# A change to a kernel

A Trainium2 kernel in raw Bass. Each change is traced through the code before it is run; then its result is given, and at the end why.

## The inputs

From the reference program:

~~~python
D_MODEL = 1024
BATCH = 1
SEQ = 512
DEPTH = 2
DEC_BATCH = 8
DEC_SEQ = 8
PAST_LEN = 4096
PAGE_SIZE = 128
CONV_WIDTH = 512
CONV_K = 3
RET_HEADS = 4
RET_DK = 128
RET_DV = 256
RET_QK_WIDTH = RET_HEADS * RET_DK
RET_V_WIDTH = RET_HEADS * RET_DV
RET_CHUNK = 128
MEM_LEN = 256
MEM_HEADS = 4
MEM_HEAD_DIM = 128
MEM_WIDTH = MEM_HEADS * MEM_HEAD_DIM
N_BRANCH = 3
D_FF = 4 * D_MODEL
ROPE_BASE = 10000.0
LN_EPS = 1e-5
GN_EPS = 1e-6
DEEPNORM_ALPHA = (2 * DEPTH) ** 0.25
DEEPNORM_BETA = (8 * DEPTH) ** -0.25
SPLITS = (CONV_WIDTH, CONV_WIDTH, CONV_WIDTH, RET_QK_WIDTH, RET_QK_WIDTH,
          RET_V_WIDTH, RET_V_WIDTH, MEM_WIDTH, N_BRANCH * D_MODEL)
IN_WIDTH = sum(SPLITS)
kernel_name = "hybrid_conv_retention_memory_deepnorm_step"
_drawn_inputs = setup_inputs
def setup_inputs(seed: int = 0) -> dict:
    key = jax.random.key(seed)
    ks = jax.random.split(key, 24)
    f32 = jnp.float32
    nrm = lambda k, shape, scale: jax.random.normal(k, shape, f32) * scale
    return {
        "x_prompt": nrm(ks[0], (BATCH, SEQ, D_MODEL), 1.0),
        "x_sample": nrm(ks[1], (DEC_BATCH, DEC_SEQ, D_MODEL), 1.0),
        "cache_mem_k": nrm(ks[2], (DEPTH, DEC_BATCH, MEM_LEN, MEM_HEADS, MEM_HEAD_DIM), 1.0),
        "cache_mem_v": nrm(ks[3], (DEPTH, DEC_BATCH, MEM_LEN, MEM_HEADS, MEM_HEAD_DIM), 1.0),
        "state_conv": nrm(ks[4], (DEPTH, DEC_BATCH, CONV_K - 1, CONV_WIDTH), 1.0),
        "state_ret": nrm(ks[5], (DEPTH, DEC_BATCH, RET_HEADS, RET_DK, RET_DV), RET_DK ** -0.5),
        "mem_prompt": nrm(ks[6], (BATCH, MEM_LEN, D_MODEL), 1.0),
        "w_in": nrm(ks[7], (DEPTH, D_MODEL, IN_WIDTH), D_MODEL ** -0.5),
        "b_gate": nrm(ks[8], (DEPTH, N_BRANCH * D_MODEL), 0.02),
        "conv_w": nrm(ks[9], (DEPTH, CONV_K, CONV_WIDTH), CONV_K ** -0.5),
        "ret_gn_g": 1.0 + nrm(ks[10], (DEPTH, RET_V_WIDTH), 0.02),
        "w_conv_out": nrm(ks[11], (DEPTH, CONV_WIDTH, D_MODEL), CONV_WIDTH ** -0.5),
        "w_ret_out": nrm(ks[12], (DEPTH, RET_V_WIDTH, D_MODEL), RET_V_WIDTH ** -0.5),
        "w_mem_out": nrm(ks[13], (DEPTH, MEM_WIDTH, D_MODEL), MEM_WIDTH ** -0.5),
        "w_out": nrm(ks[14], (DEPTH, D_MODEL, D_MODEL), DEEPNORM_BETA * D_MODEL ** -0.5),
        "w_mem_kv": nrm(ks[15], (DEPTH, D_MODEL, 2 * MEM_WIDTH), D_MODEL ** -0.5),
        "ln1_g": 1.0 + nrm(ks[16], (DEPTH, D_MODEL), 0.02),
        "ln1_b": nrm(ks[17], (DEPTH, D_MODEL), 0.02),
        "w_up": nrm(ks[18], (DEPTH, D_MODEL, D_FF), D_MODEL ** -0.5),
        "w_down": nrm(ks[19], (DEPTH, D_FF, D_MODEL), DEEPNORM_BETA * D_FF ** -0.5),
        "ln2_g": 1.0 + nrm(ks[20], (DEPTH, D_MODEL), 0.02),
        "ln2_b": nrm(ks[21], (DEPTH, D_MODEL), 0.02),
    }
def setup_inputs(seed=0):
    import zlib
    import numpy as np
    out = dict(_drawn_inputs(seed))
    spreads = {}
    factors = {'b_gate': 8.0, 'ret_gn_g': 8.0}
    for name, (base, spread) in spreads.items():
        noise = np.random.default_rng([zlib.crc32(name.encode()), seed]).standard_normal(out[name].shape)
        drawn = base * np.exp(spread * noise) if base else spread * noise
        out[name] = __import__('jax').numpy.asarray(drawn.astype(out[name].dtype))
    for name, factor in factors.items():
        out[name] = (out[name] * factor).astype(out[name].dtype)
    return out
~~~

## The kernel

This version passes the check below. Parts that the changes do not touch are left out, as marked.

~~~python
import numpy as np
import concourse.bass as bass
from concourse import mybir
F32 = mybir.dt.float32
F32R = mybir.dt.float32r
ALU = mybir.AluOpType
ACT = mybir.ActivationFunctionType
AX = mybir.AxisListType
DEPTH = 2
D = 1024
SEQ, NB, TS = 512, 8, 8
NS = NB * TS
N = NS + SEQ
HALF = N // 2
P = 128
KT = D // P
CW, H, DK, DV, ML = 512, 4, 128, 256, 256
# ... lines 18 to 27 left out
C_CB, C_CC, C_CH, C_RQ, C_MQ, C_GATE = 0, 512, 1024, 1536, 4608, 5120
T_RQK, T_RV, T_RG, T_RO, T_KV, T_MQ, T_CC, T_CH, T_CB = 0, 8, 16, 24, 40, 48, 52, 56, 60
T_AM, T_WO, T_FF, TILES = 64, 96, 104, 168
STATE_RING = 6
SEVEN = ((0, 0), (1, 0), (None, 1), (None, 2), (1, 1), (None, 3), (None, 4))
GRP = NB // 2
GT = GRP * TS
# ... lines 35 to 37 left out
RING = 4
PIECE = KT * P
K_COS = 0
K_SIN = K_COS + N
K_DMP = K_SIN + N
K_DMS = K_DMP + H * P
K_QDP = K_DMS + H * NS
K_QDS = K_QDP + H * P
K_KDP = K_QDS + H * NS
K_KDS = K_KDP + H
K_ID = K_KDS + H * GRP
K_MEAN = K_ID + P
# ... lines 50 to 56 stand in the diff
    SIDE[2] += [("o", _c), ("ot", _c)]
    SIDE[3] += [("o", _c), ("ot", _c)]
SIDE[0] += [("sc", "s")] + [("kvs", _i) for _i in range(NB)]
SIDE[1] += [("kt", "s")] + [("kvs", _i) for _i in range(NB)]
SIDE[2] += [("o", "s"), ("ot", "s")]
for _h in range(H):
    for _b in (0, 1):
        SIDE[2 * (_h % 2) + _b] += [("qk", _h), ("pt", _h)] + [("pv", _h)] * (_b == 0)
SIDE[0] += [("pt", "s"), ("vt", "s")]
SIDE[1] += [("pv", "s")]
SIDE[3] += [("qk", "s")]
for _x in range(2):
    SIDE[0] += [("shift", _x), ("mean", _x)]
    SIDE[1] += [("shift", _x), ("mean", _x)]
    SIDE[2] += [("sq", _x)]
    SIDE[3] += [("sq", _x)]
def use(l, bank, tag):
    return l * len(SIDE[bank]) + SIDE[bank].index(tag) + 1
def layers(nc, xT, memT, kT_cache, v_cache, conv_state, ret_state, w_in, w_conv_out, w_ret_out,
# ... lines 76 to 85 left out
    stage = place("stage", [P, 2, KT, 2 * P], F32)
    w_hi = place("w_hi", [P, RING, PIECE], F32R)
    w_lo = place("w_lo", [P, RING, PIECE], F32R)
    x_hi = place("x_hi", [P, KT, N], F32R)
    x_lo = place("x_lo", [P, KT, N], F32R)
# ... lines 91 to 100 left out
    x_short = place("x_short", [P, KT, 2 * NS], F32R, a_r)
# ... lines 102 to 105 left out
    S = place("S", [P, H, DV], F32, a_r + 8192)
# ... lines 107 to 122 left out
    v_low = place("v_low", [NS, H * DV], F32, a_r + 4 * 4 * N)
# ... lines 124 to 176 left out
    def const3(first, a, b, p=P):
# ... lines 178 to 187 left out
    gp = nc.alloc_psum_tensor("gp", [P, 4, 512], F32)
    qb = nc.alloc_psum_tensor("qb", [P, 4, 512], F32)
    def pair(par):
        return gp[:, 2 * par:2 * par + 2, 0:HALF]
    COLS = (slice(0, HALF), slice(HALF, N))
# ... lines 193 to 195 left out
    split_done = sem("split_done")
    tile_done = sem("tile_done")
    pair_free = [sem(f"pair_free{i}") for i in range(2)]
    stage_full = [sem(f"stage_full{i}") for i in range(2)]
    hi_done = sem("hi_done")
    split_begun = sem("split_begun")
    side_full = [sem(f"side_full{i}") for i in range(4)]
    side_free = [sem(f"side_free{i}") for i in range(4)]
    dve_step = sem("dve_step")
    table_in, vec_in, hist_in, mem_in = (sem(n) for n in ("table_in", "vec_in", "hist_in", "mem_in"))
# ... lines 206 to 212 left out
    values_done = sem("values_done")
# ... lines 214 to 227 left out
    v_ready = sem("v_ready")
    v_low_in = sem("v_low_in")
# ... lines 230 to 258 left out
    km_out, st_out, tail_out, y_out = sem("km_out"), sem("st_out"), sem("tail_out"), sem("y_out")
    def filled(eng, l, bank, tag):
        eng.wait_ge(side_full[bank], use(l, bank, tag))
    def drained(eng, l, bank, tag):
        eng.wait_ge(side_free[bank], use(l, bank, tag) + 1)
    def tile_is_done(eng, l, t):
        eng.wait_ge(tile_done, l * TILES + t + 1 + RING)
    def pair_no(l, g, p):
        return (l * 3 + g - 1) * 4 + p
    def square_of(h, k):
        if h == 1 and k >= 6:
            return var[:, COLS[1]] if k == 6 else sq_more[:, :]
# ... lines 271 to 276 stand in the diff
        t = T_FF + 16 * g + 2 * p
        eng.wait_ge(stage_full[p % 2], l * (TILES * 4) + (t - t % 4) * 4 + 16)
    def seven_free(eng, l, g, p, n):
        if p == 0:
            tile_is_done(eng, l, T_FF + 16 * g - 4 + n // 2)
        else:
            eng.wait_ge(prod_done, 7 * pair_no(l, g, p - 1) + n + 1)
    def t_sum(i):
        return qb[:, i, :].rearrange("p (k c) -> p k c", k=4)
    def relu_of(p):
        return (relu, relu_odd)[p % 2]
    block_cm = nc.Block()
# ... lines 289 to 301 stand in the diff
        for q in range(KT):
            rows = slice(q % 4 * 2 * P, (q % 4 + 1) * 2 * P)
            src = w_in[0:1, rows, C_RQ + q // 4 * 2 * P:C_RQ + (q // 4 + 1) * 2 * P]
            sp.dma_start(stage[:, q // 4, q % 4 * 2:q % 4 * 2 + 2, :],
                         src.rearrange("l (k p) c -> p (l k) c", p=P)).then_inc(first_in[q], 16)
        for p in range(KT // 2):
            sp.dma_start(**x_pair(1, p)).then_inc(x_in[1][p], 16)
        sp.dma_start(table_sb[:, 0:K_DMP], table[:, 0:K_DMP]).then_inc(rope_in, 16)
        four(0, 4 + T_RQK, w_in, 512 + C_RQ)
# ... lines 311 to 317 stand in the diff
            for j in range(2):
                four(l, j * 4 + T_KV, w_mem_kv, j * 512)
            four(l, T_MQ, w_in, C_MQ)
            four(l, T_CC, w_in, C_CC)
            for j in range(2):
                four(l, j * 4 + T_CH, w_in, j * (C_CB - C_CH) + C_CH)
            for br, w in ((0, w_conv_out), (1, w_mem_out)):
                for j in range(4):
                    load(l, j * 4 + T_AM + 16 * br, 0,
                         w_in[bass.ds(l, 1), :, bass.ds(j * 2 * P + C_GATE + 2 * D * br, 2 * P)])
                    load(l, j * 4 + T_AM + 16 * br + 2, 1, w[bass.ds(l, 1), :, bass.ds(j * 2 * P, 2 * P)])
            for j in range(2):
                four(l, j * 4 + T_WO, w_out, j * 512)
            for g in range(4):
                for j in range(2):
                    four(l, g * 16 + j * 4 + T_FF, w_up, g * D + j * 512)
                for j in range(2):
                    four(l, g * 16 + j * 4 + T_FF + 8, w_down, j * 512, bass.ds(g * D, D))
        for h in range(2):
            for k in range(KT):
                sp.wait_ge(y_ready[h], k + 1)
                sp.dma_start(yT[k * P:(k + 1) * P, COLS[h]], y[:, k, COLS[h]]).then_inc(y_out, 16)
        sp.wait_ge(y_out, 32 * KT)
        sp.wait_ge(km_out, 32 * DEPTH)
        sp.wait_ge(st_out, 16 * DEPTH)
        sp.wait_ge(tail_out, 16 * DEPTH)
        for i in range(STATE_RING):
            sp.wait_ge(s_out_done[i], 16 * state_loads(i) * DEPTH)
    @block.gpsimd
    def _(pool):
        pool.sem_inc(split_done, RING)
        def split_four(l, first, rows=(KT, KT), high_made=False, behind=None):
            n = l * TILES + first
            for s in range(RING):
                if behind is None:
                    pool.wait_ge(tile_done, n + s + 1)
                else:
                    pool.wait_ge(prod_done, 7 * behind[1] + min(2 * s + 2, 7))
                    if s == 1:
                        for i in (1, 0):
                            hidden_low(l, behind[0], 2, i)
                if s % 2 == 0 and not high_made:
                    pool.wait_ge(stage_full[s // 2], l * (TILES * 4) + first * 4 + 16)
                pool.sem_inc(split_begun, 1)
                nk = rows[s // 2]
                raw = stage[:, s // 2, 0:nk, (s % 2) * P:(s % 2 + 1) * P]
                hi, lo = (w[:, s, 0:nk * P].rearrange("p (k c) -> p k c", k=nk) for w in (w_hi, w_lo))
                if not high_made:
                    nc.gpsimd.tensor_scalar(hi, raw, 1.0, 1.0, ALU.mult, ALU.mult).then_inc(hi_done, 1)
                pool.wait_ge(hi_done, n + s + 1)
                for k in range(0, nk, 2):
# ... lines 369 to 374 stand in the diff
            raw = quarter(p, *SEVEN[n])
            hi, lo = seven_slot(w_hi, n), seven_slot(w_lo, n)
            pool.wait_ge(raw_high, 3 * q + i + 1)
            for k in (0, 2):
                ins = nc.gpsimd.tensor_tensor(lo[:, k:k + 2, :], raw[:, k:k + 2, :], hi[:, k:k + 2, :].bitcast(F32),
                                              ALU.subtract)
            ins.then_inc(raw_split, 1)
        def hidden_low(l, g, p, i):
            pool.wait_ge(act_high, 2 * pair_no(l, g, p) + 2 - i)
# ... lines 384 to 391 stand in the diff
                split_four(l, it * RING + T_MQ)
            with pool.Fori(0, (T_WO - T_AM) // RING) as it:
                split_four(l, it * RING + T_AM, rows=(KT, KT // 2))
            split_four(l, T_WO)
            split_four(l, T_WO + 4)
            split_four(l, T_FF, high_made=True)
            with pool.Fori(1, 4) as it:
                split_four(l, it * RING + T_FF)
            for g in range(1, 4):
                for p in range(4):
                    raw_low(l, g, p, 0)
# ... lines 403 to 410 left out
                    pool.sem_inc(hi_done, 2)
                    pool.sem_inc(split_done, 2)
# ... lines 413 to 416 left out
        for q in range(KT):
            pool.wait_ge(first_hi, q + 1)
            for k in (q % 4 * 2, q % 4 * 2 + 1):
                hi, lo = (w[:, q // 4 * 2:q // 4 * 2 + 2, k * P:(k + 1) * P] for w in (w_hi, w_lo))
# ... lines 421 to 423 left out
            if q % 4 == 3:
                pool.wait_ge(first_split, q + 1)
                pool.sem_inc(stage_full[q // 4], 16)
                pool.sem_inc(hi_done, 2)
                pool.sem_inc(split_done, 2)
# ... lines 429 to 431 left out
        for k in range(LAST_BY_POOL, KT):
            nc.gpsimd.tensor_tensor(r[:, k, COLS[1]], r[:, k, COLS[1]], racc[:, COLS[1]],
                                    ALU.subtract).then_inc(last_centred, 1)
    @block.tensor
    def _(pe):
        mm = nc.tensor.matmul
        pe.sem_inc(tile_done, RING)
        def product(l, t, half_t, i, hi, lo, nk=KT, wait_k=None, within=None):
            pe.wait_ge(split_done, l * TILES + t + 1 + RING)
            pe.wait_ge(pair_free[i % 2], l * (TILES // 2) + half_t + 1)
            n, last = 0, None
            for k in range(nk):
                if wait_k is not None:
# ... lines 445 to 452 left out
            last.then_inc(tile_done, 1)
        def half_product(l, t, part):
            i = t % 2
            if part == 0:
                pe.wait_ge(split_done, l * TILES + t + 1 + RING)
                pe.wait_ge(pair_free[i], l * (TILES // 2) + t // 2 + 1)
# ... lines 459 to 464 left out
            if part == 1:
                last.then_inc(tile_done, 1)
# ... lines 467 to 472 left out
        def may_start_a(l, t, j):
            pe.wait_ge(split_done, l * TILES + t + j + 1 + RING)
            pe.wait_ge(pair_free[j // 2], l * (TILES // 2) + t // 2 + 1)
# ... lines 476 to 500 left out
        def four_b(l, t, bank_free):
            for j in range(2):
                pe.wait_ge(bank_free, l * 4 + j + 1)
            for k in range(KT):
                pe.wait_ge(x_ready[1], x_count(l, t) + k + 1)
                for j in range(2):
                    last = half_rows(j, 1, *X, [k])
                    if k == KT - 1:
                        last.then_inc(tile_done, 1)
            for j in (2, 3):
                pe.wait_ge(bank_free, l * 4 + j + 1)
                half_rows(j, 1, *X, range(KT)).then_inc(tile_done, 1)
        def x_count(l, t):
            return l * 16 + (8 if t >= T_FF else 0)
        def closing_four(l, t, x, hi, lo):
            for j in range(4):
                may_start_a(l, t, j)
                half_rows(j, 0, hi, lo, range(KT)).then_inc(half_done, 1)
            for j in range(4):
# ... lines 520 to 524 left out
                last.then_inc(tile_done, 1)
        def tiles_of(buf, first=None):
# ... lines 527 to 534 left out
        def take(l, bank, tag):
            pe.wait_ge(side_free[bank], use(l, bank, tag))
        def f32(out, lhsT, rhs, start=True, stop=True, shared=False):
            return mm(out, lhsT, rhs, start=start, stop=stop, **({"skip_group_check": True} if shared else {}))
        def average(bank, rows, start=True, stop=True):
            last = f32(qb[:, bank, 0:HALF], per_d, rows, start=start, stop=stop)
            if stop:
                last.then_inc(side_full[bank], 1)
# ... lines 543 to 547 left out
        def norm_stats(l, x, h):
            n, cols = l * 2 + x, COLS[h]
# ... lines 550 to 558 left out
            average(2 + h, sqacc[:, cols], stop=False)
            if h == 0:
                pe.wait_ge(added_a, n * 4 + 4)
            else:
                for k in range(4, KT - 1):
                    pe.wait_ge(pair_free[(k - 4) // 2], l * (TILES // 2) + (T_WO + 4, TILES - 4)[x] // 2 + 1 + k % 2 + 1)
                    average(h, r[:, k, cols], start=False, stop=False)
                    pe.wait_ge(half_sq[h], n * 4 + k - 4 + 1)
                    average(2 + h, square_of(h, k), start=False, stop=False)
                pe.wait_ge(pair_free[1], l * (TILES // 2) + (T_FF, TILES)[x] // 2 + 1)
            average(h, r[:, KT - 1, cols], start=False)
            pe.wait_ge(half_sq[h], n * 4 + 4)
            average(2 + h, square_of(h, KT - 1), start=False)
        def transpose(out, in_, p=P):
            return nc.tensor.transpose(out, in_, ident[0:p, 0:p])
        def flip(out, in_, p=P):
            return f32(out, in_, ident[0:p, 0:p])
        for l in range(DEPTH):
            four_a(l, T_RQK, ks_between=lambda: norm_stats(l - 1, 1, 1) if l else None)
            four_b(l, T_RQK, rot_a)
# ... lines 579 to 609 stand in the diff
                half_product(l, T_RO + i, part)
            def scores(c):
                cols = slice(NS + c * P, NS + (c + 1) * P)
                take(l, 0, ("sc", c))
                for h in range(H):
                    last = f32(qb[:, 0, h * P:(h + 1) * P], kT[:, h, cols], qT[:, h, cols])
                last.then_inc(side_full[0], 1)
                take(l, 1, ("kt", c))
                for h in range(H):
                    last = transpose(qb[:, 1, h * P:(h + 1) * P], kT[:, h, cols])
                last.then_inc(side_full[1], 1)
            def outputs(c):
                drained(pe, l, 0, ("sc", c))
                for bank in (2, 3):
                    take(l, bank, ("o", c))
# ... lines 625 to 629 left out
                    last.then_inc(side_full[bank], 1)
                drained(pe, l, 1, ("kt", c))
                for bank in (0, 1):
# ... lines 633 to 636 left out
                    last.then_inc(side_full[bank], 1)
            def turned(c):
                for bank in (2, 3):
# ... lines 640 to 643 left out
                    last.then_inc(side_full[bank], 1)
            def sample_scores():
# ... lines 646 to 648 left out
                last.then_inc(side_full[0], 1)
# ... lines 650 to 652 left out
                last.then_inc(side_full[1], 1)
            def sample_out(h, g):
                return qb[h * GT:(h + 1) * GT, 2, g * DV:(g + 1) * DV]
            def sample_outputs(step):
                if step == 0:
                    drained(pe, l, 0, ("sc", "s"))
# ... lines 659 to 666 left out
                if step == GRP - 1:
                    last.then_inc(side_full[2], 1)
# ... lines 669 to 673 left out
            def sample_states(step, hp):
# ... lines 675 to 677 left out
                for bank in (0, 1):
                    take(l, bank, ("kvs", 2 * step + hp))
                for h in (2 * hp, 2 * hp + 1):
                    for g in range(2):
                        rows = slice(g * GT, (g + 1) * GT)
                        last = f32(qb[:, g, (h % 2) * DV:(h % 2 + 1) * DV], keys[rows, h * P:(h + 1) * P],
                                   v[rows, 0, h * DV:(h + 1) * DV])
                        if h % 2:
                            last.then_inc(side_full[g], 1)
            def sample_turned():
                drained(pe, l, 2, ("o", "s"))
                take(l, 2, ("ot", "s"))
                for n in range(4):
                    last = transpose(qb[:, 2, n * P:(n + 1) * P], on[:, n // 2, (n % 2) * P:(n % 2 + 1) * P])
                last.then_inc(side_full[2], 1)
            pe.wait_ge(table_in, 16)
# ... lines 694 to 700 stand in the diff
            scores(1)
            swish(1, 0)
            turned(0)
            swish(1, 1)
            outputs(1)
            swish(2, 0)
            scores(2)
            swish(2, 1)
            turned(1)
            swish(3, 0)
            outputs(2)
# ... lines 712 to 754 left out
            for i in range(4):
                t = T_KV + i
                pe.wait_ge(split_done, l * TILES + t + 1 + RING)
                pe.wait_ge(pair_free[i % 2], l * (TILES // 2) + t // 2 + 1)
# ... lines 759 to 764 left out
                last.then_inc(tile_done, 1)
            for i in (0, 2):
                t = T_KV + 4 + i
                pe.wait_ge(split_done, l * TILES + t + 2 + RING)
                pe.wait_ge(pair_free[i // 2], l * (TILES // 2) + (T_KV + 4) // 2 + 1)
# ... lines 770 to 776 left out
                last.then_inc(tile_done, 2)
# ... lines 778 to 790 left out
            def qk(h):
                b0 = 2 * (h % 2)
                for bank in (0, 1):
# ... lines 794 to 797 left out
                    last.then_inc(side_full[b0 + bank], 1)
            def pt(h):
                b0 = 2 * (h % 2)
                pe.wait_ge(p_ready, l * 5 + h + 1)
                for m in (0, 1):
# ... lines 803 to 805 left out
                    last.then_inc(side_full[b0 + m], 1)
            def pv(h):
                b0 = 2 * (h % 2)
                drained(pe, l, b0, ("pt", h))
                drained(pe, l, b0 + 1, ("pt", h))
                for m in (0, 1):
                    last = f32(qb[:, b0, :], vm[:, m, h * P:(h + 1) * P], pT[:, m, :], start=(m == 0), stop=(m == 1))
                last.then_inc(side_full[b0], 1)
            def sample_qk(*samples):
                for b in samples:
# ... lines 816 to 823 left out
                    last.then_inc(side_full[3] if b == NB - 1 else kv_used, 1)
            def sample_pt():
# ... lines 826 to 829 left out
                last.then_inc(side_full[0], 1)
            def sample_pv(*samples):
                for b in samples:
                    if b == 0:
                        take(l, 1, ("pv", "s"))
                        drained(pe, l, 0, ("pt", "s"))
# ... lines 836 to 887 left out
            drained(pe, l, 0, ("vt", "s"))
# ... lines 889 to 900 left out
            def seven_products(g, p):
# ... lines 902 to 907 left out
                def one(n, bank, rows, start):
                    hi, lo = rows
# ... lines 910 to 915 left out
                pe.wait_ge(pair_free[0], l * (TILES // 2) + half_t + 1)
                one(0, a, rows_of(0, 0), True)
                pe.wait_ge(raw_split, 3 * q + 2)
                pe.wait_ge(pair_free[1], l * (TILES // 2) + half_t + 1)
# ... lines 920 to 936 left out
                pe.sem_inc(tile_done, 2)
            def mlp(g, first=False, last=False):
# ... lines 939 to 946 left out
                for i in range(4 if last else 8):
                    product(l, g * 16 + T_FF + 8 + i, g * 8 + (T_FF + 8 + i) // 2, i, *B,
                            wait_k=(lambda k: pe.wait_ge(hid_ready, l * 32 + g * 8 + (k + 1 if first else k // 2 * 2 + 2)
# ... lines 950 to 959 left out
    def _(act):
        act_fn = nc.scalar.activation
        for p in range(KT // 2):
            rows = slice(2 * p * P, (2 * p + 2) * P)
            act.dma_start(r[:, 2 * p:2 * p + 2, COLS[0]],
                          xT[rows, COLS[0]].rearrange("(k p) c -> p k c", p=P)).then_inc(x_in[0][p], 16)
        for q in range(KT):
            act.wait_ge(first_in[q], 16)
            hi = w_hi[:, q // 4 * 2:q // 4 * 2 + 2, q % 4 * 2 * P:(q % 4 + 1) * 2 * P]
            act_fn(hi.rearrange("p s (k c) -> p k s c", k=2),
                   stage[:, q // 4, q % 4 * 2:q % 4 * 2 + 2, :].rearrange("p k (s c) -> p k s c", s=2),
                   ACT.Copy).then_inc(first_hi, 1)
# ... lines 972 to 977 left out
        for l in range(DEPTH):
            def weights_high(t):
                s = t % RING
                tile_is_done(act, l, t - RING)
                if s == 0:
                    act.wait_ge(hi_done, l * TILES + t)
                if s % 2 == 0:
                    act.wait_ge(stage_full[s // 2], l * (TILES * 4) + (t - s) * 4 + 16)
                act_fn(w_hi[:, s, :].rearrange("p (k c) -> p k c", k=KT),
                       stage[:, s // 2, :, (s % 2) * P:(s % 2 + 1) * P], ACT.Copy).then_inc(hi_done, 1)
# ... lines 988 to 991 left out
            def rot_first_half(l, j):
                act.wait_ge(half_done, l * 16 + j + 1)
                act.wait_ge(rot_done, l * 8 + 2)
                turn(l, j, lambda p: gp[p, j, 0:HALF], rot4[:, j]).then_inc(rot_a, 1)
# ... lines 996 to 1000 left out
            act_fn(x_short[:, :, NS:2 * NS], x_lo[:, :, 0:NS].bitcast(F32), ACT.Copy).then_inc(short_in, 1)
            act.dma_start(vec[:, :], vectors[bass.ds(l, 1), :, :].rearrange("l p c -> (l p) c")).then_inc(vec_in, 16)
            act.dma_start(hist[:, :, :, :].rearrange("p a b c -> p (a b c)"),
                          conv_state[bass.ds(l, 1), :, :].rearrange("l p c -> (l p) c")).then_inc(hist_in, 16)
            for j in range(4):
                tile_is_done(act, l, T_RQK + j)
                act.wait_ge(rot_a_done, l * 4 + j + 1)
                turn(l, j, lambda p: gp[p, j, 0:HALF], rot4[:, j]).then_inc(rot_in, 1)
                act.wait_ge(rot_in, l * 8 + j + 1)
                act.sem_inc(pair_free[j // 2], 1)
            for i in range(4, 8):
                tile_is_done(act, l, T_RQK + i)
                if i >= 6:
                    act.wait_ge(rot_done, l * 8 + i + 1)
                turn(l, i, lambda p: gp[p, 2 * (i % 2):2 * (i % 2) + 2, 0:HALF],
                     rot[:, i % 2].rearrange("p c (a b) -> p c a b", a=2)).then_inc(rot_in, 1)
                act.wait_ge(rot_in, l * 8 + i + 1)
                act.sem_inc(pair_free[i % 2], 1)
            def state_in(j):
                b = j // 2 + GRP * (j % 2)
                act.dma_start(s_in(j), ret_state[bass.ds(l, 1), b, :, :, :].rearrange("l h d e -> d (l h) e")
# ... lines 1022 to 1035 stand in the diff
                    act.wait_ge(pair_free[i % 2], l * (TILES // 2) + (T_RG + i - 2) // 2 + 2)
                act_fn(halves(tmp[:, i % 2, :]), pair(i % 2), ACT.Sigmoid).then_inc(sig_in, 1)
            def root(c, n):
                act.wait_ge(var_in, l * 5 + c + 1)
                act_fn(sd[:, 0:n], ve[:, 0:n], ACT.Sqrt).then_inc(std_in, 1)
            act.wait_ge(vec_in, l * 16 + 16)
            act.wait_ge(rot_done, l * 8 + 8 + 2)
            def turned(c):
                for bank in (2, 3):
                    filled(act, l, bank, ("ot", c))
                    act_fn(oT[:, 4 * (bank - 2):4 * (bank - 1), NS + c * P:NS + (c + 1) * P],
                           qb[:, bank, :].rearrange("p (a b) -> p a b", a=4), ACT.Copy).then_inc(oT_ready, 1)
                    act.wait_ge(oT_ready, l * 8 + 2 * c + bank - 1)
                    act.sem_inc(side_free[bank], 1)
            def state_out(step):
                for g in range(2):
                    drained(act, l, g, ("kvs", 2 * step + 1))
                    j = 2 * step + g
                    act.dma_start(ret_sample[bass.ds(l, 1), step + GRP * g, :, :, :].rearrange("l h d e -> d (l h) e"),
# ... lines 1055 to 1067 left out
            drained(act, l, 0, ("kv", NCH - 1))
            drained(act, l, 1, ("kv", NCH - 1))
# ... lines 1070 to 1090 left out
            drained(act, l, 1, ("kvs", NB - 1))
# ... lines 1092 to 1095 left out
            for i in range(4):
                if i == 0:
                    act.wait_ge(pair_free[1], l * (TILES // 2) + (T_RO + 7) // 2 + 2)
# ... lines 1099 to 1101 left out
            for i in range(4):
                tile_is_done(act, l, T_KV + i)
                act_fn(km[:, i, :], gp[:, 2 * (i % 2), 0:ML], ACT.Copy).then_inc(km_ready, 1)
                act.wait_ge(km_ready, l * 8 + i + 1)
                act.sem_inc(pair_free[i % 2], 1)
                weights_high(T_KV + 4 + i)
            for i in (0, 2):
                tile_is_done(act, l, T_KV + 5 + i)
                for m in range(2):
                    act_fn(vm[:, m, i * P:(i + 2) * P], gp[:, i + m, 0:2 * P], ACT.Copy).then_inc(km_ready, 1)
                    act.wait_ge(km_ready, l * 8 + 4 + i + m + 1)
                    act.sem_inc(pair_free[i // 2], 1)
            act.dma_start(kT_new[bass.ds(l, 1), :, :, :].rearrange("l p h m -> (l p) h m"), km[:, :, :]).then_inc(km_out, 16)
            act.dma_start(v_new[bass.ds(l, 1), :, :].rearrange("l (m p) c -> p (l m) c", p=P), vm[:, :, :]).then_inc(km_out, 16)
            for t0, buf, s in ((T_MQ, mq, mq_ready), (T_CC, cc, cc_in)):
                for i in range(4):
                    tile_is_done(act, l, t0 + i)
                    act_fn(halves(buf[:, i, :]), pair(i % 2), ACT.Copy).then_inc(s, 1)
                    act.wait_ge(s, l * 4 + i + 1)
                    act.sem_inc(pair_free[i % 2], 1)
# ... lines 1122 to 1124 left out
            def cache_in(i):
                src = (kT_cache[bass.ds(l, 1), i, :, :].rearrange("l p c -> (l p) c") if i < NB else
                       v_cache[bass.ds(l, 1), i - NB, :, :].rearrange("l (m p) c -> p (l m) c", p=P))
                dst = kv_slot(i) if i < NB else kv_slot(i).rearrange("p (m c) -> p m c", m=2)
                act.dma_start(dst, src).then_inc(kv_full[i % KV_RING], 16)
# ... lines 1130 to 1138 left out
            def conv_gate(n):
                t = T_AM + 4 * (n // 2) + n % 2
                if n >= 4:
                    act.wait_ge(pair_free[n % 2], l * (TILES // 2) + (t - 8 + 2) // 2 + 2)
                gate_tile(l, t, n % 4, 0 if n < KT else 2, n % KT)
            def exps(n, banks, width, p, out):
                act.wait_ge(nb_ready, l * 5 + n + 1)
                for t in range(4):
                    ins = act_fn(out[0:p, t, :], qb[0:p, banks[t // 2], (t % 2) * ML:(t % 2 + 1) * ML], ACT.Exp,
                                 bias=nb[0:p, n % 2, t:t + 1], scale=ATT_SCALE, accum_out=rs[0:p, n % 2, t:t + 1])
                    if t % 2:
                        ins.then_inc(side_free[banks[t // 2]], 1)
# ... lines 1151 to 1153 left out
            def transposed(h):
                b0 = 2 * (h % 2)
                for m in range(2):
# ... lines 1157 to 1159 left out
                    act_fn(pT[:, m, :], qb[:, b0 + m, :], ACT.Copy).then_inc(side_free[b0 + m], 1)
# ... lines 1161 to 1276 left out
            def relu_first_half(j):
                act.wait_ge(half_done, l * 16 + 8 + j + 1)
                act.wait_ge(hid_ready, l * 32 + 2)
                act_fn(relu4[:, j, :], gp[:, j, 0:HALF], ACT.Relu).then_inc(relu_a, 1)
            act_fn(lb1_scaled[:, :], vec[:, V_LB1:V_LB1 + KT], ACT.Copy, scale=ALPHA).then_inc(lb1_in, 1)
# ... lines 1282 to 1288 left out
            def relu_tile(g, i):
# ... lines 1290 to 1293 left out
                act.sem_inc(pair_free[i % 2], 1)
            for j in range(4):
                tile_is_done(act, l, T_FF + j)
                act.wait_ge(hidden_a, l * 4 + j + 1)
                act_fn(relu4[:, j, :], gp[:, j, 0:HALF], ACT.Relu).then_inc(relu_in, 1)
                act.wait_ge(relu_in, l * 8 + j + 1)
                act.sem_inc(pair_free[j // 2], 1)
# ... lines 1301 to 1304 left out
            def sums_high(k):
# ... lines 1306 to 1308 left out
                act_fn(s_hi[:, :, k, :], s_raw[:, :, :], ACT.Copy).then_inc(s_high, 1)
            def raw_to_bank(g, p):
# ... lines 1311 to 1314 left out
                act_fn(t_sum(2), quarter(p, 0, 1), ACT.Copy).then_inc(b12_in, 1)
            def seven_high(g, p, n):
# ... lines 1317 to 1319 left out
                if k_half is not None:
                    act_fn(seven_slot(w_hi, n), quarter(p, k_half, i), ACT.Copy).then_inc(raw_high, 1)
                else:
                    act.wait_ge(t_made, 4 * q + i)
                    act_fn(seven_slot(w_hi, n), t_sum((0, 1, 2, 3)[i - 1]), ACT.Copy).then_inc(t_high, 1)
            def keep_part(q, n, bank, i):
# ... lines 1326 to 1328 left out
                act_fn(part[:, i, :], gp[:, bank, 0:HALF], ACT.Copy).then_inc(part_in, 1)
            def hidden_high(g, p, i):
                q = pair_no(l, g, p)
                act.wait_ge(act_made, 2 * q + 2 - i)
                act_fn(b_hi[:, 2 * p + i, :], relu_of(p)[:, i, :], ACT.Copy).then_inc(act_high, 1)
# ... lines 1334 to 1371 left out
    def _(dve):
        vec_ = nc.vector
# ... lines 1374 to 1381 left out
        for i in range(2):
            dve.sem_inc(pair_free[i], 1)
        for i in range(4):
            dve.sem_inc(side_free[i], 1)
        dve.sem_inc(rot_done, 2)
        dve.sem_inc(hid_ready, 2)
        for h in range(2):
            for k in range(KT):
                if k % 2 == 0:
                    dve.wait_ge(x_in[h][k // 2], 16)
                split(x_hi[:, k, COLS[h]], x_lo[:, k, COLS[h]], r[:, k, COLS[h]]).then_inc(x_ready[h], 1)
# ... lines 1393 to 1395 left out
        for l in range(DEPTH):
            dve.sem_clear(dve_step)
            steps[0] = 0
            def rotate(dst, pair_of, cols):
                link(vec_.tensor_tensor(pair_of[:, 0], pair_of[:, 0], table_sb[:, K_COS + cols.start:K_COS + cols.stop],
                                        ALU.mult))
                link(vec_.tensor_tensor(pair_of[:, 1], pair_of[:, 1], table_sb[:, K_SIN + cols.start:K_SIN + cols.stop],
                                        ALU.mult))
                return vec_.tensor_tensor(dst[:, cols], pair_of[:, 0], pair_of[:, 1], ALU.add)
            for j in range(4):
                dve.wait_ge(rot_a, l * 4 + j + 1)
                rotate(qT[:, j], rot4[:, j], COLS[0]).then_inc(rot_a_done, 1)
            for j in range(4):
                dve.wait_ge(rot_in, l * 8 + j + 1)
                rotate(qT[:, j], rot4[:, j], COLS[1]).then_inc(rot_done, 1)
# ... lines 1411 to 1420 stand in the diff
                                          ALU.mult, ALU.mult).then_inc(pair_free[i % 2], 1)
            dve.wait_ge(vec_in, l * 16 + 16)
            def spread(c, groups):
                for h in range(groups):
                    if h % 2 == 0:
                        filled(dve, l, 2 + h // 2, ("o", c))
                    ins = vec_.bn_stats(bst[:, h, :], qb[:, 2 + h // 2, (h % 2) * DV:(h % 2 + 1) * DV])
                link(ins)
                for h in range(groups):
                    ins = vec_.bn_aggr(mv[:, h, :], bst[:, h, :])
                link(ins)
                vec_.tensor_scalar(ve[:, 0:groups], mv[:, 0:groups, 1], GN_EPS, None, ALU.add).then_inc(var_in, 1)
            def group_norm(c, groups):
# ... lines 1434 to 1436 left out
                for h in range(groups):
                    ins = vec_.tensor_scalar(on[:, h, :], qb[:, 2 + h // 2, (h % 2) * DV:(h % 2 + 1) * DV],
                                             mv[:, h, 0:1], rstd[:, h:h + 1], ALU.subtract, ALU.mult)
                    if h % 2:
                        ins.then_inc(side_free[2 + h // 2], 1)
            def decays(c):
                cols = slice(NS + c * P, NS + (c + 1) * P)
                link(vec_.tensor_tensor(qd[:, :, :], qT[:, :, cols], const3(K_QDP, H, P), ALU.mult))
                filled(dve, l, 0, ("sc", c))
                vec_.tensor_tensor(sc[:, :, :], qb[:, 0, :].rearrange("p (a b) -> p a b", a=H),
                                   const3(K_DMP, H, P), ALU.mult).then_inc(side_free[0], 1)
                filled(dve, l, 1, ("kt", c))
                vec_.tensor_tensor(kn[:, :].rearrange("p (a b) -> p a b", a=H), qb[:, 1, :].rearrange("p (a b) -> p a b", a=H),
                                   const3(K_KDP, H, 1).to_broadcast([P, H, P]), ALU.mult).then_inc(side_free[1], 1)
            def state(c):
                for bank in (0, 1):
# ... lines 1453 to 1456 left out
                    ins.then_inc(side_free[bank], 1)
                drained(dve, l, 1, ("kv", c))
            def gated(k):
# ... lines 1460 to 1464 left out
                vec_.tensor_tensor(b_lo[:, k, NS:N], t, b_hi[:, k, NS:N].bitcast(F32), ALU.subtract).then_inc(b_ready, 1)
            def masked_queries():
                link(vec_.memset(q_of[:, :, :, :], 0.0))
                for b in range(NB):
                    cols, own = slice(b * TS, (b + 1) * TS), slice(b % GRP * TS, (b % GRP + 1) * TS)
# ... lines 1470 to 1472 left out
            def sample_scores():
                filled(dve, l, 0, ("sc", "s"))
                vec_.tensor_tensor(sc[:, :, 0:NS], qb[:, 0, 0:H * NS].rearrange("p (a b) -> p a b", a=H),
                                   const3(K_DMS, H, NS), ALU.mult).then_inc(side_free[0], 1)
                filled(dve, l, 1, ("kt", "s"))
                vec_.tensor_copy(keys, qb[0:NS, 1, :]).then_inc(side_free[1], 1)
                drained(dve, l, 1, ("kt", "s"))
            def masked_keys(step):
# ... lines 1481 to 1483 left out
                vec_.tensor_tensor(dst[0:NS, :].rearrange("p (a b) -> p a b", a=H), keys.rearrange("p (a b) -> p a b", a=H),
                                   const3(K_KDS + step * H, H, 1, NS).to_broadcast([NS, H, P]), ALU.mult).then_inc(knb_ready, 1)
            def new_state(step, hp):
                for g in range(2):
# ... lines 1488 to 1492 left out
                    ins.then_inc(side_free[g], 1)
# ... lines 1494 to 1546 left out
            for g in range(2):
                cols = slice(g * GT, (g + 1) * GT)
# ... lines 1549 to 1551 left out
            ins.then_inc(side_free[2], 1)
            drained(dve, l, 2, ("ot", "s"))
# ... lines 1554 to 1673 left out
            def norm(x, ahead):
# ... lines 1675 to 1678 left out
                def add(m):
# ... lines 1680 to 1692 left out
                def add_half(h, k):
                    j = k - 4
                    half = vec_.tensor_tensor
# ... lines 1696 to 1866 left out
            def quarter_out(g, p, which):
                q = pair_no(l, g, p)
                t, a = relu_of(p), (0, 3)[p % 2]
                n, parts, i, bank, column, half = ((2, 1, 0, 2, 0, 0), (5, 3, 2, 1, 1, 0),
# ... lines 1871 to 1977 left out
    ins = {
        "xT": c(np.concatenate([a["x_sample"].reshape(NS, D), a["x_prompt"].reshape(SEQ, D)]).T),
        "memT": c(a["mem_prompt"].reshape(ML, D).T),
        "kT_cache": c(a["cache_mem_k"].transpose(0, 1, 4, 3, 2).reshape(DEPTH, NB, P, H * ML)),
        "v_cache": c(a["cache_mem_v"].reshape(DEPTH, NB, ML, CW)),
        "conv_state": c(a["state_conv"].reshape(DEPTH, NB, 2, 4, P).transpose(0, 4, 3, 1, 2).reshape(DEPTH, P, 64)),
# ... lines 1984 to 1986 left out
        ins[w] = c(a[w])
# ... lines 1988 to 2006 left out
~~~

## The check

Each version is built for the chip and then run in the instruction-level simulator with its race detector on. The run must end, and the outputs must be finite and agree with the reference within bounds. A version can fail by a data race, a semaphore race, a deadlock, NaN or inf, wrong values, a read of memory that it has not written, or a refusal by the build. The simulator fills memory that was never written with NaN and refuses most reads of bytes that still belong to an earlier tile.

## Change 1, to the kernel above

~~~diff
--- before.py
+++ after.py
@@ -50,7 +50,7 @@
 K_ALL = K_MEAN + P
 V_BG, V_GN, V_CONV, V_LG1, V_LB1, V_LG2, V_LB2 = 0, 24, 32, 44, 52, 60, 68
 V_ALL = 76
-SIDE = [[], [], [], []]
+SIDE = [[("v", 0)], [("v", 1)], [("v", 1)], [("v", 1)]]
 for _c in range(NCH):
     SIDE[0] += [("sc", _c), ("kv", _c)]
     SIDE[1] += [("kt", _c), ("kv", _c)]
@@ -271,6 +271,12 @@
         return sq[:, k % 2, COLS[h]]
     def seven_slot(w, n):
         return w[:, n // 2, n % 2 * 4 * P:(n % 2 + 1) * 4 * P].rearrange("p (k c) -> p k c", k=4)
+    def value_rows(w, s, k):
+        return w[:, s, k * 4 * P:(k + 1) * 4 * P]
+    def value_bank(j, t):
+        if j == 0:
+            return gp[:, t - 1, :] if t else qb[:, 0, :]
+        return (gp[:, 3, :], qb[:, 2, :], qb[:, 3, :], qb[:, 1, :], gp[:, 2, :])[t]
     def quarter(p, k_half, column):
         return stage[:, p % 2, 4 * k_half:4 * k_half + 4, column * P:(column + 1) * P]
     def pair_landed(eng, l, g, p):
@@ -289,13 +295,13 @@
     block = block_cm.__enter__()
     @block.sync
     def _(sp):
-        def load(l, t, half, src):
-            sp.wait_ge(split_done, l * TILES + t + 2)
+        def load(l, t, half, src, after=None):
+            sp.wait_ge(split_done, l * TILES + (t + 2 if after is None else after))
             rows = src.shape[0] * src.shape[1] // P
             sp.dma_start(stage[:, half, 0:rows, :], src.rearrange("l (k p) c -> p (l k) c", p=P)).then_inc(stage_full[half], 16)
-        def four(l, t, w, col, rows=slice(0, D)):
+        def four(l, t, w, col, rows=slice(0, D), after=None):
             for i in range(2):
-                load(l, t + 2 * i, i, w[bass.ds(l, 1), rows, bass.ds(col + i * 2 * P, 2 * P)])
+                load(l, t + 2 * i, i, w[bass.ds(l, 1), rows, bass.ds(col + i * 2 * P, 2 * P)], after)
         def x_pair(h, p):
             rows = slice(2 * p * P, (2 * p + 2) * P)
             return dict(out=r[:, 2 * p:2 * p + 2, COLS[h]], in_=xT[rows, COLS[h]].rearrange("(k p) c -> p k c", p=P))
@@ -311,7 +317,7 @@
         sp.dma_start(table_sb[:, K_DMP:K_ALL], table[:, K_DMP:K_ALL]).then_inc(table_in, 16)
         for l in range(DEPTH):
             for j in range(2 if l == 0 else 0, 6):
-                four(l, j * 4 + T_RQK, w_in, j * 512 + C_RQ)
+                four(l, j * 4 + T_RQK, w_in, j * 512 + C_RQ, after=j * 4 + 4 if j in (3, 4) else None)
             for j in range(2):
                 four(l, j * 8 + T_RO, w_in, j * 512 + C_GATE + D)
                 four(l, j * 8 + T_RO + 4, w_ret_out, j * 512)
@@ -369,6 +375,26 @@
                     ins = nc.gpsimd.tensor_tensor(lo[:, k:k + 2, :], raw[:, k:k + 2, :],
                                                   hi[:, k:k + 2, :].bitcast(F32), ALU.subtract)
                 ins.then_inc(split_done, 1)
+        def split_rows(l, first):
+            n = l * TILES + first
+            for s in range(RING):
+                pool.wait_ge(tile_done, n + s + 1)
+                if s == 0:
+                    for half in range(2):
+                        pool.wait_ge(stage_full[half], l * (TILES * 4) + first * 4 + 16)
+                for k in range(2):
+                    hi, lo = (value_rows(w, s, k).rearrange("p (a c) -> p a c", a=2) for w in (w_hi, w_lo))
+                    raw = stage[:, :, 2 * s + k, :]
+                    ins = nc.gpsimd.tensor_scalar(hi, raw, 1.0, 1.0, ALU.mult, ALU.mult)
+                ins.then_inc(hi_done, 1)
+                pool.wait_ge(hi_done, n + s + 1)
+                for k in range(2):
+                    hi, lo = (value_rows(w, s, k).rearrange("p (a c) -> p a c", a=2) for w in (w_hi, w_lo))
+                    raw = stage[:, :, 2 * s + k, :]
+                    for half in range(2):
+                        ins = nc.gpsimd.tensor_tensor(lo[:, half, :], raw[:, half, :], hi[:, half, :].bitcast(F32),
+                                                      ALU.subtract)
+                ins.then_inc(split_done, 1)
         def raw_low(l, g, p, i):
             n = (0, 1, 4)[i]
             q = pair_no(l, g, p)
@@ -384,8 +410,11 @@
             nc.gpsimd.tensor_tensor(b_lo[:, 2 * p + i, :], relu_of(p)[:, i, :], b_hi[:, 2 * p + i, :].bitcast(F32),
                                     ALU.subtract).then_inc(hid_ready, 1)
         def layer(l, last):
-            with pool.Fori(0, T_KV // RING - 1) as it:
-                split_four(l, it * RING + RING)
+            split_four(l, RING)
+            for j in range(2):
+                split_rows(l, T_RV + j * RING)
+            with pool.Fori(0, (T_KV - T_RG) // RING) as it:
+                split_four(l, it * RING + T_RG)
             with pool.Fori(0, 2) as it:
                 split_four(l, it * RING + T_KV, high_made=True)
             with pool.Fori(0, (T_AM - T_MQ) // RING) as it:
@@ -579,31 +608,37 @@
             for i in range(4, 8):
                 product(l, T_RQK + i, (T_RQK + i) // 2, i, *X)
             pe.wait_ge(short_in, l + 1)
-            with pe.Fori(0, 2) as j:
-                for i in (0, 2):
-                    pe.wait_ge(split_done, l * TILES + j * 4 + T_RV + i + 2 + RING)
-                    for t in (1, 2, 3, 4, 0):
-                        first = 0 if t == 0 else NS + (t - 1) * P
-                        if t == 1:
-                            pe.wait_ge(pair_free[0], l * (TILES // 2) + j * 2 + (T_RV + i) // 2 + 1)
-                        elif t == 0:
-                            pe.wait_ge(pair_free[1], l * (TILES // 2) + j * 2 + (T_RV + i) // 2 + 1)
-                        out = gp[:, 2, 0:2 * P] if t == 0 else gp[:, (t - 1) // 2, (t - 1) % 2 * 2 * P:((t - 1) % 2 + 1) * 2 * P]
-                        n = 0
-                        for k in range(KT):
+            for j in range(2):
+                for s in range(RING):
+                    pe.wait_ge(split_done, l * TILES + T_RV + 4 * j + s + 1 + RING)
+                    for t in (1, 2, 3, 4, 0) if j == 0 else (3, 1, 2, 4, 0):
+                        if s == 0:
+                            if j == 0 and t in (1, 3):
+                                pe.wait_ge(pair_free[t // 2], l * (TILES // 2) + T_RV // 2 + 1)
+                            elif j == 0 and t == 0:
+                                take(l, 0, ("v", 0))
+                            elif j == 1 and t in (1, 2, 3):
+                                take(l, (2, 3, 1)[t - 1], ("v", 1))
+                            elif j == 1 and t == 4:
+                                pe.wait_ge(pair_free[1], l * (TILES // 2) + T_RV // 2 + 3)
+                        first = NS + (t - 1) * P
+                        for k in (2 * s, 2 * s + 1):
                             if t == 0:
-                                for w in (w_hi, w_lo):
-                                    last = mm(out, x_short[:, k, :], w[:, i:i + 2, k * P:(k + 1) * P],
-                                              start=(n == 0), stop=(n == 2 * KT - 1))
-                                    n += 1
-                                continue
-                            for x, w in ((x_hi, w_hi), (x_hi, w_lo), (x_lo, w_hi)):
-                                last = mm(out, x[:, k, first:first + P], w[:, i:i + 2, k * P:(k + 1) * P],
-                                          start=(n == 0), stop=(n == 3 * KT - 1))
-                                n += 1
-                        if t == 4:
-                            last.then_inc(values_done, 1)
-                    last.then_inc(tile_done, 2)
+                                terms = ((x_short[:, k, :], w_hi), (x_short[:, k, :], w_lo))
+                            else:
+                                terms = tuple((x[:, k, first:first + P], w)
+                                              for x, w in ((x_hi, w_hi), (x_hi, w_lo), (x_lo, w_hi)))
+                            for n, (x, w) in enumerate(terms):
+                                last = mm(value_bank(j, t), x, value_rows(w, s, k % 2), start=(k == n == 0),
+                                          stop=(k == KT - 1 and n == len(terms) - 1))
+                        if s == RING - 1:
+                            if j == 1 and t in (1, 2, 3):
+                                last.then_inc(side_full[(2, 3, 1)[t - 1]], 1)
+                            elif t == 4:
+                                last.then_inc(values_done, 1)
+                    last.then_inc(tile_done, 1)
+                    if j == 0 and s == RING - 1:
+                        pe.sem_inc(side_full[0], 1)
             def swish(i, part):
                 half_product(l, T_RG + i, part)
             def ret_gate(i, part):
@@ -694,7 +729,7 @@
             pe.wait_ge(rot_done, l * 8 + 8 + 2)
             scores(0)
             swish(0, 0)
-            pe.wait_ge(v_ready, l * 4 + 4)
+            pe.wait_ge(v_ready, l * 5 + 5)
             pe.wait_ge(pair_free[1], l * (TILES // 2) + T_RG // 2 + 1)
             outputs(0)
             swish(0, 1)
@@ -1022,14 +1057,32 @@
                               ).then_inc(s_in_full[j % STATE_RING], 16)
             for j in range(3):
                 state_in(j)
-            for i in range(4):
-                cols = slice(i * 2 * P, (i + 1) * 2 * P)
-                act.wait_ge(values_done, l * 4 + i + 1)
-                act_fn(v[:, 1:5, cols], gp[:, 0:2, :].rearrange("p a (b c) -> p (a b) c", b=2), ACT.Copy).then_inc(v_ready, 1)
-                act.wait_ge(v_ready, l * 4 + i + 1)
-                act.sem_inc(pair_free[0], 1)
-                tile_is_done(act, l, T_RV + 2 * i + 1)
-                act_fn(v_low[:, cols], gp[NS:P, 2, 0:2 * P], ACT.Copy).then_inc(v_low_in, 1)
+            cols = [slice(j * 4 * P, (j + 1) * 4 * P) for j in range(2)]
+            act.wait_ge(values_done, l * 2 + 1)
+            act_fn(v[:, 3:5, cols[0]], gp[:, 2:4, :], ACT.Copy).then_inc(v_ready, 1)
+            act.wait_ge(v_ready, l * 5 + 1)
+            act.sem_inc(pair_free[1], 2)
+            act_fn(v[:, 1:3, cols[0]], gp[:, 0:2, :], ACT.Copy).then_inc(v_ready, 1)
+            act.wait_ge(v_ready, l * 5 + 2)
+            act.sem_inc(pair_free[0], 4)
+            tile_is_done(act, l, T_RV + 3)
+            act_fn(v_low[:, cols[0]], qb[NS:P, 0, :], ACT.Copy).then_inc(v_low_in, 1)
+            filled(act, l, 1, ("v", 1))
+            act_fn(v[:, 3, cols[1]], qb[:, 1, :], ACT.Copy).then_inc(v_ready, 1)
+            act.wait_ge(v_ready, l * 5 + 3)
+            act.sem_inc(side_free[1], 1)
+            for bank in (2, 3):
+                filled(act, l, bank, ("v", 1))
+            act_fn(v[:, 1:3, cols[1]], qb[:, 2:4, :], ACT.Copy).then_inc(v_ready, 1)
+            act.wait_ge(v_ready, l * 5 + 4)
+            for bank in (2, 3):
+                act.sem_inc(side_free[bank], 1)
+            act.wait_ge(values_done, l * 2 + 2)
+            act_fn(v[:, 4, cols[1]], gp[:, 2, :], ACT.Copy).then_inc(v_ready, 1)
+            act.wait_ge(v_ready, l * 5 + 5)
+            act.sem_inc(pair_free[1], 1)
+            tile_is_done(act, l, T_RV + 7)
+            act_fn(v_low[:, cols[1]], gp[NS:P, 3, :], ACT.Copy).then_inc(v_low_in, 1)
             def sigmoid(i):
                 tile_is_done(act, l, T_RG + i)
                 if i >= 2:
@@ -1411,10 +1464,13 @@
             for i in range(4, 8):
                 dve.wait_ge(rot_in, l * 8 + i + 1)
                 rotate(kT[:, i - 4], rot[:, i % 2], slice(0, N)).then_inc(rot_done, 1)
-            for i in range(4):
-                cols = slice(i * 2 * P, (i + 1) * 2 * P)
-                dve.wait_ge(v_low_in, l * 4 + i + 1)
-                vec_.tensor_tensor(v[0:NS, 0, cols], v_low[:, cols], gp[0:NS, 2, 0:2 * P], ALU.add).then_inc(pair_free[1], 1)
+            for j in range(2):
+                cols = slice(j * 4 * P, (j + 1) * 4 * P)
+                dve.wait_ge(v_low_in, l * 2 + j + 1)
+                vec_.tensor_tensor(v[0:NS, 0, cols], v_low[:, cols], value_bank(j, 0)[0:NS, :], ALU.add).then_inc(
+                    pair_free[1] if j else side_free[0], 1)
+            drained(dve, l, 0, ("v", 0))
+            dve.wait_ge(pair_free[1], l * (TILES // 2) + T_RG // 2 + 1)
             def swish(i):
                 dve.wait_ge(sig_in, l * 8 + i + 1)
                 vec_.scalar_tensor_tensor(halves(sil[:, i, :]), pair(i % 2), vcol(V_GN + i), halves(tmp[:, i % 2, :]),
~~~

### Trace

1. Hunks in order.
 - `SIDE`: one new first entry on each of the four qb banks.
 - `value_rows`, `value_bank`: row-wise weight slots; banks in gp and qb.
 - `load`/`four`: an `after` threshold on `split_done`, used for j = 3, 4.
 - Pool `split_rows`: stage, w_hi, w_lo, `hi_done`, `split_done`. `layer`: a new order of splits.
 - PE values: eight row steps in place of column pairs; `side_full`, `values_done`, `tile_done`.
 - PE `v_ready` threshold 4 → 5 per layer.
 - ACT: five copies into `v`, two into `v_low`; `pair_free`, `side_free`.
 - DVE: two adds instead of four, plus two waits.

2. SIDE. `use(l, bank, tag)` is `l * len + index + 1`. ("v", 0) on bank 0 has use 1 in layer 0; `side_free[0]` starts at 1, so the take passes. ("sc", 0) becomes use 2. Each bank now needs one more full and one more free per layer. Bank 0: full by `pe.sem_inc(side_full[0], 1)`, free by DVE at j = 0. Banks 1, 2, 3: full by the last matmul of t = 3, 1, 2; free by three ACT `sem_inc`. The counts balance. In layer 1 the takes require every layer 0 use drained, norm uses included.

3. Does the bare `pe.sem_inc(side_full[0], 1)` signal too early, as the PSUM page of the Trainium skill warns for sequencer instructions? Nothing printed waits for ("v", 0) on `side_full`; ACT reads qb bank 0 after `tile_is_done(act, l, T_RV + 3)`, carried by the last t = 0 matmul. The next printed wait, ("sc", 0), needs 2, and that second increment is a later matmul's own. Earlier fills were already drained by `take(l, 0, ("v", 0))`. This closes on the matmul increment.

4. Loads. `split_done` starts at 4 and gains one per tile. Tiles 8..11 (j = 2) keep the thresholds 10 and 12: tiles 4,5 split, then 6,7. Tiles 12..15 overwrite both stage halves, and each row step reads both halves, so all of tile 11 must be split: 4 + 12 = 16 = `j * 4 + 4`. Tile 16 needs 4 + 16 = 20, also met. Tile 20 (j = 5) has thresholds 22 and 24, right after `split_four` of 16..19.

5. `split_rows`. Stage waits: `first * 4 + 16` is 48 for first = 8, the third group's count on each half; 64 for 12. Slot s waits `tile_done >= n + s + 1`: for n = 8, s = 0 that is 9 = 4 + tiles 0..4, so tile 4 has left slot 0. For n = 12 it is 13, tile 8 done. `raw = stage[:, :, 2 * s + k, :]` is [128, 2, 256], and `value_rows` is 512 columns seen as 2 x 256: rows 2s and 2s+1, columns 0..511, filling 1024 = PIECE. `hi_done` gains one per s and the wait `n + s + 1` agrees. The increment is on the second of two hi instructions; each Q7 core takes its own 16 partitions in order, and the low part reads the same partitions. The low subtractions cover both halves and both rows before `split_done`.

6. Layer order: 4..7, 8..11, 12..15, then `(40 - 16) // 4 = 6` groups, 16..39. The old loop had nine groups from 4; the same tiles are covered.

7. `split_four` also executes `pool.sem_inc(split_begun, 1)`, and `split_rows` does not. Eight increments per layer vanish. Does a wait count them? No printed line waits on `split_begun`; any waiter would lie in left-out lines. The printed ACT path for high parts, `weights_high`, uses `tile_done`, `hi_done` and `stage_full` only. Nothing printed turns this into a fault, though it stays a residual risk of a hang.

8. PE, j = 0. `value_bank(0, t)`: t = 1..4 to gp 0..3, t = 0 to qb 0. Waits at s = 0: t = 1 on `pair_free[0] >= 5`, t = 3 on `pair_free[1] >= 5`, covering banks 0,1 and 2,3. j = 1: t = 3, 1, 2 to qb 1, 2, 3, each after its take; t = 4 to gp 2 after `pair_free[1] >= 7`; t = 0 to gp 3 afterwards in order. The 7 is 5 plus ACT's `sem_inc(pair_free[1], 2)`, issued after `v_ready` confirms that gp 2:4 was copied.

9. Accumulation. `start=(k == n == 0)` is true only for k = 0, n = 0; stop is at k = 7 and the last term. Five groups stay open together, each in its own bank. The PSUM page's zero region is one bank by the quadrants written, so no group clears another. An output is 512 fp32, one bank. The sum for t = 1..4 is still hi·hi + hi·lo + lo·hi over eight k; for t = 0, `x_short` gives high rows in 0..63 and low rows in 64..127. The same products as before.

10. ACT copies. gp 2:4 → `v[:, 3:5]` is t = 3, 4; gp 0:2 → `v[:, 1:3]`; qb 1 → v 3 is t = 3; qb 2:4 → v 1:3; gp 2 → v 4. All match `value_bank`. `values_done` of 1 comes on t = 4 at s = 3, after t = 1..3 on the in-order array; 2 comes likewise. Layer counts: `values_done` 2, `v_ready` 5, `v_low_in` 2; the thresholds use the same multiples.

11. Is a bank touched by two engines? While ACT reads gp 0:2, PE works in gp 2 and gp 3 only after the release of pair 1, and in qb. While ACT reads qb 1, PE may write qb 2, 3 or gp 2, 3. While ACT reads gp 2, PE writes gp 3. DVE's add on qb 0 follows `v_low_in`, raised by ACT's read of that bank; the same holds for gp 3. No overlap.

12. pair_free totals. Pair 0: ACT adds 4, 5 → 9. Pair 1: ACT adds 2 and 1, DVE adds 1 at j = 1, 5 → 9. `T_RG // 2 + 1` is 9, so swish(1) waits for the DVE add. No waiter wants pair 0 at 6..8. ACT's last increment precedes `v_low_in`, which DVE needs, so the increments are ordered.

13. Readers of v. `outputs(0)` follows `v_ready >= 5` and `pair_free[1] >= 9`; the second covers `v[0:NS, 0]` for both column halves, because DVE executes in FIFO order. `scores(0)` takes qb 0 at 2, which the first DVE add supplies. S spans a_r + 8192..12288 and v_low starts at a_r + 9216, so they overlap; DVE waits for `pair_free[1] >= 9` before moving on, so its v_low reads are finished.

14. Cycle check. PE at j = 1, t = 4 needs ACT, which needs only `values_done` 1. ACT's `tile_is_done(T_RV + 3)` comes from j = 0, and `filled` 1 from t = 3 at s = 3, which depends on pool tiles 12..15. Those need loads after `split_done` 16, and tile 11's split needs tile 7 done. Nothing points back.

15. Operands. DVE adds take one PSUM input; Pool touches SBUF only; ACT reads up to two banks, 1024 elements, below its 4K PSUM limit. The moving operand is 512 columns, the stated maximum.

16. Weighing. The riskiest access is PE overwriting gp 2 at j = 1, closed by `pair_free[1] >= l * 84 + 7`. The only open item is the dropped `split_begun` count, without a printed waiter. The printed lines forecast a pass.

Verdict before the run: it passes the check (chance of passing: 77 in 100).

### Result

The version passed the check. It also gave the right result on a Trainium2 chip.

## Why change 1 passed

A near version failed with a data race:

~~~text
RaceCondition: Single-core race (core 0)
WRITE(S_66) without proper synchronization with prior op READ(v_low_79) which is DVE instruction #69, but this WRITE is only synchronized with DVE instructions through #67.
Prior Instruction I-20207 : DVE TensorTensor wait:S[v_low_in]>=1 out=[dt.float32@v_76_set:[[5120, 64], [1, 512]]] in=[dt.float32@v_low_79_set:[[1024, 64], [1, 512]], dt.float32@qb_set:[[2048, 64], [1, 512]]] op=AluOpType.add  update:S[side_free0]++1
Current Instruction I-20211 : DVE Memset wait:S[vec_in]>=16 out=[dt.float32@S_66_set:[[1024, 128], [1, 1024]]] mode=Const constant=0  update:S[dve_step]++1
~~~

From that version to this one:

~~~diff
--- before.py
+++ after.py
@@ -1470,4 +1470,6 @@
                 vec_.tensor_tensor(v[0:NS, 0, cols], v_low[:, cols], value_bank(j, 0)[0:NS, :], ALU.add).then_inc(
                     pair_free[1] if j else side_free[0], 1)
+            drained(dve, l, 0, ("v", 0))
+            dve.wait_ge(pair_free[1], l * (TILES // 2) + T_RG // 2 + 1)
             def swish(i):
                 dve.wait_ge(sig_in, l * 8 + i + 1)
~~~

The easiest break is SBUF reuse. `S` covers a_r + 8192 to 12288 and `v_low` covers a_r + 9216 to 13312. The j = 0 add reads 9216 to 11264, the j = 1 add 11264 to 13312, and DVE then zeroes `S`. The near version's message names the j = 0 add, which updates `side_free0`, and the memset, whose own wait is `vec_in`.

The added `drained(dve, l, 0, ("v", 0))` waits for 2 in layer 0, which only that add completes; `dve.wait_ge(pair_free[1], l * (TILES // 2) + T_RG // 2 + 1)` waits for 9, which needs the j = 1 add. Either line alone was not run.

The old loop ordered its overlapping reads indirectly: each add incremented `pair_free[1]`, PE waited on it before the next t = 0 product, and ACT's next `v_low_in` followed that product. Adds 0 to 2 were thus known complete at the fourth, and the fourth read 12288 to 13312, just past `S`. The new j = 0 result sits in qb bank 0 and PE's j = 1 work does not wait for its release, so that chain is gone.

The deciding rule is the checker's, from the message: DVE program order does not order a write after an earlier DVE read. The Vector page warns only of same-engine read-after-write, so whether the near version harms the chip is not shown.

The trace in hindsight. The forecast was right. Step 13 decided it: it computed the `S` and `v_low` overlap and closed it with the wait for 9. It left out `drained(dve, l, 0, ("v", 0))`, the direct wait on the add named in the near version's message, and relied on the completed j = 1 add to cover the j = 0 add before it. The message rejects a write after a read with no such wait; it does not show that the wait for 9 alone would be refused. Step 16 ranked gp bank 2 as riskiest, ahead of this reuse. Step 7 rested on left-out lines; the pass settles that the eight missing `split_begun` increments per layer break no wait. The memset of `S` was itself unprinted.

To carry over. When a change moves a product to another bank or merges copies, recheck every scratch buffer that overlaps a later tile: find the semaphore wait or explicit drain by which the writing engine learns that each earlier read, its own included, has completed, since the old chain may have run through the removed waits.
